# A change to a kernel

A Trainium2 kernel in raw Bass. Each change is traced through the code before it is run; then its result is given, and at the end why.

## The inputs

From the reference program:

~~~python
D_MODEL = 1024
BATCH = 1
SEQ = 256
DEPTH = 2
HEAD_DIM = 64
MOBA_HEADS = (D_MODEL // 2) // HEAD_DIM
MOBA_WIDTH = MOBA_HEADS * HEAD_DIM
DIFF_HEADS = (D_MODEL // 2) // (2 * HEAD_DIM)
DIFF_V_DIM = 2 * HEAD_DIM
DIFF_WIDTH = DIFF_HEADS * DIFF_V_DIM
MIX_WIDTH = MOBA_WIDTH + DIFF_WIDTH
IN_WIDTH = 3 * MOBA_WIDTH + 3 * DIFF_WIDTH
MOBA_BLOCK = 256
MOBA_TOPK = 3
MOBA_Q_CHUNK = 64
DENSE_Q_BLOCK = 128
ROPE_THETA = 500000.0
ROPE_DIM = HEAD_DIM // 4
D_FF = -(-(8 * D_MODEL) // (3 * 256)) * 256
N_MOD = 6
EPS = 1e-6
N_MEM = 256
D_MIX = D_MODEL
SB_HEADS = 8
SB_HEAD_DIM = (D_MIX // 2) // SB_HEADS
SB_WIDTH = SB_HEADS * SB_HEAD_DIM
SB_BLOCK = 128
RET_HEADS = 4
RET_HEAD_DIM = (D_MIX // 2) // RET_HEADS
RET_WIDTH = RET_HEADS * RET_HEAD_DIM
RET_CHUNK = 128
ROPE_BASE = 10000.0
IN_COLS = 3 * SB_WIDTH + 4 * RET_WIDTH
XA_HEADS = 4
XA_HEAD_DIM = D_MODEL // XA_HEADS
PEER_HEADS = 8
PEER_NKEYS = 128
PEER_N_EXPERTS = PEER_NKEYS * PEER_NKEYS
PEER_DQ = 256
def setup_inputs(seed=0):
    out = dict(first_inputs(seed))
    for name, value in second_inputs(seed + 1).items():
        if name != "x":
            out[name + "_2"] = value
    return out
def setup_inputs(seed=0):
    import zlib
    import numpy as np
    out = dict(_drawn_inputs(seed))
    spreads = {}
    factors = {'norm_mix': 3.203,
     'moba_q_norm': 5.181,
     'moba_k_norm': 5.237,
     'moba_out_norm': 3.075,
     'diff_q_norm': 4.977,
     'diff_k_norm': 4.772,
     'diff_subln': 3.96,
     'norm_ffn': 3.014,
     'mix_norm_2': 3.706,
     'sb_norm_2': 4.706,
     'ret_norm_2': 6.039,
     'xa_norm_2': 8.0,
     'mem_norm_2': 8.0,
     'peer_norm_2': 10.475,
     'final_norm_2': 31.993}
    for name, (base, spread) in spreads.items():
        noise = np.random.default_rng([zlib.crc32(name.encode()), seed]).standard_normal(out[name].shape)
        drawn = base * np.exp(spread * noise) if base else spread * noise
        out[name] = __import__('jax').numpy.asarray(drawn.astype(out[name].dtype))
    for name, factor in factors.items():
        out[name] = (out[name] * factor).astype(out[name].dtype)
    return out
~~~

## The kernel

This version passes the check below. Parts that the changes do not touch are left out, as marked.

~~~python
import math
from contextlib import ExitStack
import numpy as np
import concourse.bass as bass
from concourse import mybir
P = 128
F32 = mybir.dt.float32
F32R = mybir.dt.float32r
U32 = mybir.dt.uint32
BF16 = mybir.dt.bfloat16
F16 = mybir.dt.float16
I32 = mybir.dt.int32
# ... lines 13 to 17 left out
DEPTH = 2
FF = 2816
EPS = 1e-6
UN = 2048
# ... lines 22 to 32 left out
    def mark(self, key):
        self.n += self.by
        if not self.known:
            self.value[key] = self.n
        return self.sem, self.by
    def at(self, key):
        return self.sem, self.value[key] if self.known else 1
    def has(self, key):
        return key in self.value
# ... lines 42 to 50 left out
    def wait_ge(self, sem, value):
        if self.past.get(sem, 0) < value:
            self.past[sem] = value
            self.e.wait_ge(sem, value)
class Banks:
    def __init__(self):
        self.where, self.held, self.turn = {}, {}, 0
    def rewind(self):
        self.held, self.turn = {}, 0
    def take(self, key, b):
        if b is None:
            b = 4 + self.turn % 4
            self.turn += 1
        before = self.held.get(b)
        self.held[b] = key
        self.where[key] = b
        return b, before
class Gates:
    def __init__(self):
        self.n, self.made = 0, []
# ... lines 71 to 73 left out
        done, self.made = self.made, list(range(self.n, min(32, self.n + k)))
        self.n += len(self.made)
        return done, self.made
def lists(a):
    def wunits(name, l, n):
        return [("w", a[name][l, i]) for i in range(n)]
    def munits(l, c):
        return [("m", a["wmod"][l, c, k], l, c, k) for k in range(8)]
# ... lines 82 to 88 left out
    def first_mixer(l, after, ms):
        kv = wunits("wkv", l, 8)
        o = []
        for i, w in enumerate(wunits("win", l, 12) + kv[4:] + (kv[:4] if l else []) + wunits("wout", l, 4)):
            o.append(w)
            for _ in range(after.count(i)):
                o.append(ms.pop(0))
        return o
    units = []
    ffn = []
    for l in range(DEPTH):
        g = [(("w", a["wgate"][l, i]), ("w", a["wup"][l, i]), ("w", a["wdown"][l, i])) for i in range(11)]
        o = [g[0][0], g[0][1]]
        for i in range(1, 11):
            o += [g[i][0], g[i][1], g[i - 1][2]]
# ... lines 104 to 112 stand in the diff
        units += wunits("wo", l, 4) + wunits("pwq", l, 8) + wunits("pu", l, 64)
        units += wunits("pv", l, 64)
    return units
def program(nc, a, out):
# ... lines 117 to 124 left out
    def at(name, off, n, dt):
        return nc.alloc_sbuf_tensor_at(name, [P, n], dt, offset=base + off)
# ... lines 127 to 129 left out
    HTH = at("hth", 57344, UN, F32R)
    HTL = at("htl", 65536, UN, F32R)
# ... lines 132 to 136 left out
    MTH = at("mth", 73728 + 4 * 28672, 2048, F32R)
    MTL = at("mtl", 73728 + 4 * 30720, 2048, F32R)
    SM = at("small", 204800, 2000, F32)
# ... lines 140 to 142 left out
    bank = [ctx.enter_context(nc.psum_tensor(f"bank{i}", [P, 512], F32)) for i in range(8)]
    banks = Banks()
    def psum(key):
        return bank[banks.where.get(key, 0)]
    def ag(o, n):
        return AG[:, o:o + n]
# ... lines 149 to 158 left out
    COND = SM[:, 1160:1168]
# ... lines 160 to 162 left out
    ONES = SM[:, 1272:1274]
    NHALF = SM[:, 1368:1400]
# ... lines 165 to 172 stand in the diff
    ROWG = ag(8192, 512)
    CS = ag(8704, 64)
# ... lines 175 to 179 left out
    TMP = ag(11264, 2048)
    ROPE = ag(10496, 512)
    PRQ, PRV, QKT, PR, PTR, OO = 13312, 17408, 19456, 23552, 25088, 26624
# ... lines 183 to 193 left out
    units = lists(a)
    place_of = [u for u, x in enumerate(units) if x[0] == "w"]
# ... lines 196 to 214 left out
    ends = {("mix1", l): first["wout", l] + 3 for l in range(DEPTH)}
    ends.update({("ffn", l): first["ffn", l] + 32 for l in range(DEPTH)})
    ends.update({("mix2", l): first["wout2", l] + 3 for l in range(DEPTH)})
    ends.update({("x", l): first["wo", l] + 3 for l in range(DEPTH)})
# ... lines 219 to 228 stand in the diff
    d_x = [signal(f"in_x{t}", 16) for t in range(2)]
    d_mem = [signal(f"in_mem{t}", 16) for t in range(2)]
    d_raw = [signal(f"in_raw{i}", 16) for i in range(NRAW + 2)]
    d_kout = signal("k_out", 16)
    d_kvout = [signal(f"kv_out{l}", 16) for l in range(DEPTH)]
# ... lines 234 to 237 left out
    unit, hi_read, turned, scored, valued, modsum, gated = (signal(x) for x in (
        "pe_unit", "pe_hi_read", "pe_turned", "pe_scored", "pe_valued", "pe_modsum", "pe_gated"))
    hi, took_a, squared, part_hi, a_set, a_soft = (signal(x) for x in (
        "act_hi", "act_took", "act_squared", "act_part_hi", "act_setup", "act_soft"))
    lo, took_v, part_lo, mac, v_set, normal, v_soft, roped_v, top, hot = (signal(x) for x in (
# ... lines 243 to 248 left out
    def landed(on, u):
        _, i, n = order_of[u]
# ... lines 251 to 255 left out
    def normed(on, name, q):
        on.wait_ge(*(part_lo if name[0] in ("mix1", "ffn") else took_v).at((*name, q)))
# ... lines 258 to 260 left out
    def moved(on, l, c):
        if c:
            on.wait_ge(*took_v.at(("mc", l, 1)))
        on.wait_ge(*took_v.at(("mc", l, c)))
# ... lines 265 to 270 left out
    def y_done(on, stage, i):
        on.wait_ge(*unit.at(ends[stage] if i == 3 else ("y", *stage, i)))
# ... lines 273 to 288 left out
    def tensor(e, on):
        used = [0]
        def clear(key, b=None):
            b, held = banks.take(key, b)
            if took_a.has(held):
                on.wait_ge(*took_a.at(held))
# ... lines 295 to 311 stand in the diff
        def a_unit(key, H, L, ready, between=None, b=None):
            k = take()
            b = clear(key, b)
            h, w = whi(k).rearrange("p (k n) -> p k n", k=8), wlo(k).rearrange("p (k n) -> p k n", k=8)
            o = [bank[b][:, n * 256:(n + 1) * 256] for n in range(2)]
            c = [slice(n * 128, (n + 1) * 128) for n in range(2)]
            for n in range(2):
                for q in range(8):
                    if n == 0 and q % 2 == 0:
                        ready(q // 2)
                    e.matmul(o[n], h[:, q, c[n]], H[:, q * 256:(q + 1) * 256], start=n == 0 and q == 0, stop=False,
                             skip_group_check=True)
                    m = e.matmul(o[n], h[:, q, c[n]], L[:, q * 256:(q + 1) * 256], start=False, stop=False,
                                 skip_group_check=True)
                if n == 0 and between is not None:
                    between()
            m.then_inc(*hi_read.mark(k))
            on.wait_ge(*lo.at(k))
            for n in range(2):
                for q in range(8):
                    m = e.matmul(o[n], w[:, q, c[n]], H[:, q * 256:(q + 1) * 256], start=False, stop=q == 7,
# ... lines 333 to 340 stand in the diff
            h, w = whi(k).rearrange("p (k n) -> p k n", k=4), wlo(k).rearrange("p (k n) -> p k n", k=4)
            for pair in range(2):
                ready(2 * half + pair)
                for t in range(2):
                    for q in (2 * pair, 2 * pair + 1):
                        o = (half * 4 + q) * 256 + t * 128
                        e.matmul(psum(keys[t])[:, :], H[:, o:o + 128], h[:, q, :], start=half == 0 and q == 0,
                                 stop=False, skip_group_check=True)
                        m = e.matmul(psum(keys[t])[:, :], L[:, o:o + 128], h[:, q, :], start=False, stop=False,
# ... lines 350 to 359 left out
            m.then_inc(*unit.mark(k))
        def c_unit(stage, H, L, o, opens, closes, ready):
# ... lines 362 to 376 left out
            def low(i):
# ... lines 378 to 381 left out
                if i == 3:
                    m.then_inc(*unit.mark(k))
                elif closes:
                    m.then_inc(*unit.mark(("y", *stage, i)))
# ... lines 386 to 407 left out
        def turn_all(name, src, dg):
            on.wait_ge(*normal.at((*name, "diag")))
            for q in range(4):
                turn(name, q, src, dg)
        def first_mixer(l):
# ... lines 413 to 423 stand in the diff
                    on.wait_ge(*roped_v.at((l, n, "rope")))
                    for c in range(4):
                        m = e.transpose(bank[b][:, c * 128:(c + 1) * 128],
                                        ag(PRQ + n * 1024 + t * 512 + c * 128, 128), IDN)
# ... lines 428 to 434 stand in the diff
                    for q in range(4):
# ... lines 436 to 442 stand in the diff
                on.wait_ge(*took_a.at(("qt", l, nq, 1)))
                on.wait_ge(*took_a.at(("qt", l, nq + 1, 1)))
# ... lines 445 to 467 left out
            def values(i):
# ... lines 469 to 478 left out
                e.matmul(bank[o + 1][:, c:c + d], pt[:, 256:384], v[1], start=False, stop=True).then_inc(
# ... lines 480 to 491 left out
            def fill(f):
                if f < 4:
                    def ready(q):
# ... lines 495 to 497 left out
                    b_unit([("V", l, f // 2, t) for t in range(2)], MTH, MTL, f % 2, ready, b=(2, 3),
                           between=None if l else lambda: step(f * n + 1))
                else:
                    a_unit(("K", l, f - 4), MTH, MTL, lambda q: normed(on, ("m", l), q), lambda: step(f * n),
# ... lines 502 to 504 left out
            n = 2 if l else 3
            for f in range(8 if l else 4):
# ... lines 507 to 512 stand in the diff
            turn(name, q, ag(o, 2048), None)
        def project(name, stage, o):
            for i in range(4):
                c_unit(stage, HTH, HTL, i * 512, i == 0, i == 3, lambda: normed(on, name, i))
                if i == 1:
                    out_part(name, o, 2)
# ... lines 519 to 524 stand in the diff
            for i in range(11):
                a_unit(("g", l, i), HTH, HTL, lambda q: normed(on, name, q))
                a_unit(("u", l, i), HTH, HTL, lambda q: normed(on, name, q))
# ... lines 528 to 530 left out
        def second_mixer(l):
            name = ("mix2", l)
            turn_all(name, XA, DG[0])
            def ready(q):
# ... lines 535 to 556 left out
            def stick_values(h):
# ... lines 558 to 567 left out
                e.matmul(bank[1][:, o], w[:, 256:384], v[1], start=False, stop=True).then_inc(*valued.mark(("sb", l, h)))
# ... lines 569 to 580 left out
            def retention_values(h):
# ... lines 582 to 591 left out
                e.matmul(bank[3][:, o], w[:, 256:384], v[1], start=False, stop=True).then_inc(*valued.mark(("ret", l, h)))
# ... lines 593 to 624 left out
        def cross(l):
# ... lines 626 to 660 left out
            def project(h):
                c_unit(name, MTH, MTL, h * 512, h == 0, h == 3, lambda: on.wait_ge(*took_v.at(("xo", l, h))))
# ... lines 663 to 682 left out
        def peer(l):
            name = ("peer", l)
            turn_all(name, XA, DG[0])
            def ready(q):
# ... lines 687 to 701 left out
            def gate(half, g):
# ... lines 703 to 706 left out
                on.wait_ge(*hot.at((l, half, g)))
# ... lines 708 to 710 left out
                m.then_inc(*gated.mark((l, half, g)))
            plan = Gates()
            for u in range(64):
# ... lines 714 to 725 left out
                def between():
# ... lines 727 to 730 left out
            for v in range(64):
# ... lines 732 to 738 left out
                c_unit(name, HTH, HTL, (v % 2) * 512, v == 0, v == 63, lambda: on.wait_ge(*part_lo.at(("w", l, v))))
# ... lines 740 to 746 left out
    def scalar(e, on):
        at, used = [0], [0]
        def upto(k):
            while at[0] <= min(k, total - 1):
                j = at[0]
                at[0] += 1
                u = place_of[j]
                landed(on, u)
                if j >= NSP:
                    on.wait_ge(*hi_read.at(j - NSP))
                    on.wait_ge(*lo.at(j - NSP))
                e.activation(whi(j), slot[u][0], ACT.Copy).then_inc(*hi.mark(j))
        def take():
            k = used[0]
            used[0] += 1
            upto(k + 1)
            return k
# ... lines 764 to 797 left out
        def copy(dst, key, ready):
            ready()
            e.copy(dst, psum(key)[:, :]).then_inc(*took_a.mark(key))
        def head_squares(name, os, sqs, ready):
            for t in range(2):
                ready(t)
                e.activation(sqs[t], os[t], ACT.Square).then_inc(*a_soft.mark((*name, "sq", t)))
        def softmax(key, spans, scales, dst, st):
            on.wait_ge(*v_soft.at((*key, "nb")))
            for i, (c0, c1) in enumerate(spans):
# ... lines 808 to 813 stand in the diff
                turn_scaled((*name, q), g, HTH, lambda: on.wait_ge(*unit.at(last_h[0])))
        last_h = [0]
        def first_mixer(l):
# ... lines 817 to 820 left out
            def query(n):
                for t in range(2):
# ... lines 823 to 826 left out
                    dst = ag(QKT + n * 1024, 1024).rearrange("p (c t n) -> p c t n", c=4, t=2)[:, :, t]
                    e.activation(dst, psum(key)[:, :].rearrange("p (c n) -> p c n", c=4), ACT.Copy,
# ... lines 829 to 835 stand in the diff
                    for q in range(4):
                        turn_scaled(("m", l, q), COLS[:, l * 64 + 48:l * 64 + 56], MTH, since)
# ... lines 838 to 840 left out
                for t in range(2):
                    key = ("q", l, nb, t)
                    on.wait_ge(*unit.at(k))
                    if nb < 4:
# ... lines 845 to 847 left out
                        e.activation(TMP[:, t * 512:(t + 1) * 512], psum(key)[:, :], ACT.Square).then_inc(
# ... lines 849 to 851 left out
                    e.copy(dst, psum(key)[:, :]).then_inc(*took_a.mark(key))
# ... lines 853 to 865 left out
            def turn_weights(i):
# ... lines 867 to 871 left out
                e.copy(ag(PTR + (i % 4) * 384, 384), psum(key)[:, 0:384]).then_inc(*took_a.mark(key))
            n = 2 if l else 3
            def filled(f):
                on.wait_ge(*unit.at(first["kv", l] + f))
                on.wait_ge(*turned.at(("qt", l, 3, 1)))
                if f >= 4:
                    key = ("K", l, f - 4)
                    e.copy(ag(PRQ + (f - 4) * 512, 512), psum(key)[:, :]).then_inc(*took_a.mark(key))
                    return
                for t in range(2):
                    key = ("V", l, f // 2, t)
# ... lines 883 to 898 stand in the diff
                if i >= 14:
# ... lines 900 to 906 stand in the diff
                since()
                on.wait_ge(*d_kout.at(0))
# ... lines 909 to 914 stand in the diff
            take()
            last_h[0] = take()
        def feed_forward(l):
            name = ("ffn", l)
            def since():
                fence(on, name)
            squares(name, 0, XA, XN[:, 0:1024], lambda i: (since(), added(on, prior[name], i)))
            turn_moved(name, l, 2, lambda: on.wait_ge(*unit.at(last_h[0])))
# ... lines 923 to 926 left out
            for i in range(11):
                k = take()
                upto(k + 2)
                on.wait_ge(*unit.at(k))
# ... lines 931 to 938 left out
                if i >= 2:
                    on.wait_ge(*unit.at(down_of(l, i - 2)))
# ... lines 941 to 945 left out
        def second_mixer(l):
# ... lines 947 to 950 left out
            for q in range(4):
                turn_scaled((*name, q), gcols(l, 0), HTH, lambda: on.wait_ge(*unit.at(last_h[0])))
# ... lines 953 to 970 left out
            for i in range(14):
                k = take()
                on.wait_ge(*unit.at(k))
# ... lines 974 to 978 left out
                elif 6 <= i < 10:
# ... lines 980 to 982 left out
                    e.copy(ag(RT + (i % 2) * 1024, 512), psum(key)[:, :]).then_inc(*took_a.mark(key))
# ... lines 984 to 992 left out
                if i == 11:
                    for t in range(2):
                        key = ("ov", l, t)
                        on.wait_ge(*valued.at(("sb", l, 7)))
                        e.copy(os[t][:, 0:512], psum(key)[:, :]).then_inc(*took_a.mark(key))
# ... lines 998 to 1002 left out
            for t in range(2):
                key = ("ov", l, 2 + t)
                on.wait_ge(*valued.at(("ret", l, 3)))
                e.copy(os[t][:, 512:1024], psum(key)[:, :]).then_inc(*took_a.mark(key))
# ... lines 1007 to 1013 left out
        def cross(l):
# ... lines 1015 to 1018 left out
            for q in range(4):
                turn_scaled((*name, q), gcols(l, 2), HTH, lambda: on.wait_ge(*unit.at(last_h[0])))
            def query(h):
                k = take()
                key = ("xq", l, h)
                on.wait_ge(*unit.at(k))
                since()
                e.copy(ag(QTX + h * 512, 512), psum(key)[:, :]).then_inc(*took_a.mark(key))
# ... lines 1027 to 1029 left out
            def turn_weights(h):
# ... lines 1031 to 1035 left out
                e.copy(ag(PTB + (h % 2) * 512, 512), psum(key)[:, :]).then_inc(*took_a.mark(key))
            def values(h):
# ... lines 1038 to 1040 left out
                e.activation(MTH[:, h * 512:(h + 1) * 512], psum(key)[:, :], ACT.Copy).then_inc(*took_a.mark(key))
# ... lines 1042 to 1061 left out
        def peer(l):
# ... lines 1063 to 1066 left out
            for q in range(4):
                turn_scaled((*name, q), gcols(l, 4), HTH, lambda: on.wait_ge(*unit.at(last_h[0])))
# ... lines 1069 to 1072 left out
            for i in range(9):
                if i < 8:
                    k = take()
                    key = ("pq", l, i)
                    on.wait_ge(*unit.at(k))
                    since()
                    e.copy(ag(QT + i * 512, 512), psum(key)[:, :]).then_inc(*took_a.mark(key))
                if i:
# ... lines 1081 to 1083 left out
                    e.copy(ag(SC + (i - 1) * 512, 512), psum(key)[:, :]).then_inc(*took_a.mark(key))
            for u in range(64):
# ... lines 1086 to 1089 left out
                on.wait_ge(*unit.at(k))
# ... lines 1091 to 1094 left out
            def split_weights(v):
                if v < 64:
                    on.wait_ge(*took_v.at(("hot", l, v // 32, 31)))
                    on.wait_ge(*unit.at(mm1 if v < 2 else mm1 + v - 1))
# ... lines 1099 to 1106 left out
        squares(("m", 0), 1, MEM, ag(10240, 1024), lambda i: on.wait_ge(*d_mem[i // 2].at(0)))
        on.wait_ge(*v_set.at("angle"))
        e.activation(ag(8992, 32), ag(8928, 32), ACT.Sin).then_inc(*a_set.mark("sin"))
# ... lines 1110 to 1120 stand in the diff
            if i == 1:
                squares(("mix1", 0), 0, XA, XN[:, 0:1024], lambda i: on.wait_ge(*d_x[i // 2].at(0)))
        for l in range(DEPTH):
            first_mixer(l)
            feed_forward(l)
        for l in range(DEPTH):
# ... lines 1127 to 1130 left out
    def vector(e, on):
        at, used = [0], [0]
        def upto(k):
            while at[0] < len(units) and (k >= total or at[0] <= place_of[k]):
                u = at[0]
                at[0] += 1
                if units[u][0] == "w":
                    j = number[u]
                    on.wait_ge(*hi.at(j))
                    if j >= NSP:
                        on.wait_ge(*unit.at(j - NSP))
                    e.tensor_tensor(wlo(j), slot[u][0], whi(j).bitcast(F32), ALU.subtract).then_inc(*lo.mark(j))
                else:
                    modulate(u, *units[u][2:])
        def modulate(u, l, c, k):
            r, co = slot[u][0], COND[:, k:k + 1]
# ... lines 1147 to 1164 stand in the diff
            on.wait_ge(*d_cols.at(0))
            e.tensor_tensor(dst, psum(key)[:, 0:16], dst, ALU.add).then_inc(
                *(took_v.mark(key) if c == 1 else normal.mark(key)))
            if c != 1:
                g = COLS[:, l * 64 + 4 * c:l * 64 + 4 * c + 8]
                scale = shifts(l, c)[1]
                on.wait_ge(*normal.at(key))
                e.scalar_tensor_tensor(scale, scale, 1.0, g, ALU.add, ALU.mult).then_inc(*took_v.mark(key))
# ... lines 1173 to 1180 stand in the diff
            c = 16 * slot_
            on.wait_ge(*squared.at((*name, 3)))
            e.scalar_tensor_tensor(ST[:, c + 4:c + 6], ST[:, c:c + 4:2], EPS, ST[:, c + 1:c + 4:2], ALU.add,
                                   ALU.add).then_inc(*normal.mark((*name, "sum")))
# ... lines 1185 to 1203 left out
        def turn_moved(name, l, c2, free):
            bias, scale = shifts(l, c2)
            for q in range(4):
                key = (*name, q)
                if q % 2 == 0:
# ... lines 1209 to 1211 left out
                    for k in range(2):
                        c = 2 * q + k
                        e.tensor_scalar(TMP[:, c * 256:(c + 1) * 256], psum(key)[:, k * 256:(k + 1) * 256],
                                        scale[:, c:c + 1], bias[:, c:c + 1], ALU.mult, ALU.add).then_inc(
# ... lines 1216 to 1218 left out
        def add(stage, gate):
            late = []
            for i in range(4):
                key = ("y", *stage, i)
                xs = ag((i // 2) * 1024 + (i % 2) * 512, 512)
                y_done(on, stage, i)
                if gate is None:
                    e.tensor_tensor(xs, psum(key)[:, :], xs, ALU.add).then_inc(*took_v.mark(key))
                    continue
                l, c, g = gate
                on.wait_ge(*d_gate.at((l, c)))
                e.tensor_tensor(TMP[:, i * 512:(i + 1) * 512], psum(key)[:, :], g[:, (i % 2) * 512:(i % 2 + 1) * 512],
                                ALU.mult).then_inc(*took_v.mark(key))
            for i in (2, 3) if gate is not None else ():
                xs = ag(1024 + (i % 2) * 512, 512)
                on.wait_ge(*took_v.at(("y", *stage, i)))
                e.tensor_tensor(xs, TMP[:, i * 512:(i + 1) * 512], xs, ALU.add).then_inc(*normal.mark((*stage, "x", i)))
        def head_sums(name, sqs, n, d, col):
            ss = ST[:, col:col + 2 * n]
            for t in range(2):
                on.wait_ge(*a_soft.at((*name, "sq", t)))
                e.tensor_reduce(ss[:, t * n:(t + 1) * n], sqs[t].rearrange("p (n d) -> p n d", n=n), X,
                                ALU.add).then_inc(*normal.mark((*name, "ss", t)))
            on.wait_ge(*normal.at((*name, "ss", 1)))
            e.tensor_scalar(ss, ss, 1.0 / d, EPS, ALU.mult, ALU.add).then_inc(*normal.mark((*name, "mean square")))
# ... lines 1244 to 1263 left out
        def out_parts(name, l, qs):
            g = COLS[:, l * 64 + 16:l * 64 + 24] if name[0] == "o1" else gcols(l, 1)
            for q in qs:
                rest((*name, q), g, HTH, HTL)
        def first_mixer(l):
# ... lines 1269 to 1271 left out
                if l:
                    fence(on, name)
# ... lines 1274 to 1279 stand in the diff
                rs = ST[:, c + 16:c + 32]
                q = ag(PRQ + n * 1024, 1024).rearrange("p (t n d) -> p t n d", t=2, n=8)
                ra, rb = (TMP[:, 1024 + 256 * i:1280 + 256 * i].rearrange("p (t n d) -> p t n d", t=2, n=8)
# ... lines 1283 to 1306 left out
                e.tensor_tensor(q[:, :, :, 0:16], ra, rb, ALU.add).then_inc(*roped_v.mark((l, n, "rope")))
            for nb in range(6):
# ... lines 1309 to 1315 left out
                if nb < 4:
# ... lines 1317 to 1319 left out
                    for t in range(2):
                        on.wait_ge(*squared.at(("q", l, nb, t)))
                        e.tensor_reduce(ss[:, t * 8:(t + 1) * 8], v8(TMP[:, t * 512:(t + 1) * 512]), X,
                                        ALU.add).then_inc(*roped_v.mark((l, nb, "ss", t)))
                    on.wait_ge(*roped_v.at((l, nb, "ss", 1)))
                    e.tensor_scalar(ss, ss, 1.0 / 64, EPS, ALU.mult, ALU.add).then_inc(*normal.mark(("q", l, nb)))
            spans = ((0, 128), (128, 384))
            def score(i):
                def ready():
# ... lines 1329 to 1341 left out
            def combine(i):
                h = i - 8
                p, p2 = ag(PR + (i % 4) * 384, 384), XN[:, 512 + (i % 2) * 384:512 + (i % 2 + 1) * 384]
                st = 88 + 12 * h
                sm = ST[:, st:st + 12].rearrange("p (m t j) -> p m t j", m=2, t=2)[:, :, :, 2]
                ri = ST[:, 136 + 4 * h:140 + 4 * h].rearrange("p (m t) -> p m t", m=2)
                on.wait_ge(*took_a.at(("s", l, 2, 2 * h + 1)))
                e.reciprocal(ri, sm).then_inc(*v_soft.mark(("w", l, i, 0)))
                on.wait_ge(*v_soft.at(("w", l, i, 0)))
                on.wait_ge(*v_set.at("nlam"))
                e.tensor_scalar(ri[:, 1], ri[:, 1], NLAM[:, l:l + 1], None, ALU.mult).then_inc(
                    *v_soft.mark(("w", l, i, 1)))
                on.wait_ge(*v_soft.at(("w", l, i, 1)))
                for j, (c0, c1) in enumerate(spans):
                    e.tensor_scalar(p2[:, c0:c1], p2[:, c0:c1], ri[:, 1, j:j + 1], None, ALU.mult).then_inc(
                        *v_soft.mark(("w", l, i, 2)))
                on.wait_ge(*v_soft.at(("w", l, i, 2)))
                for j, (c0, c1) in enumerate(spans):
                    e.scalar_tensor_tensor(p[:, c0:c1], p[:, c0:c1], ri[:, 0, j:j + 1], p2[:, c0:c1], ALU.mult,
                                           ALU.add).then_inc(*v_soft.mark(("w", l, i)))
            os = [ag(OO + t * 1024, 1024) for t in range(2)]
            n = 2 if l else 3
# ... lines 1364 to 1373 stand in the diff
                    on.wait_ge(*took_a.at(("s", l, 0, 7)))
                    e.reciprocal(ri, sm).then_inc(*v_soft.mark(("ri", l)))
# ... lines 1376 to 1384 left out
                    head_sums(("o1", l, 0), [TMP[:, 0:512], TMP[:, 512:1024]], 8, 64, 168)
                if i == 11:
# ... lines 1387 to 1394 stand in the diff
            out_parts(("o1", l), l, (2, 3))
            take()
            take()
            add(name, (l, 0, GR[l][:, 0:1024]))
        def feed_forward(l):
            name = ("ffn", l)
# ... lines 1401 to 1406 stand in the diff
                if i < 10:
                    upto(k + 2)
            for i in range(11):
                k = take()
                upto(k + 2)
                k = take()
                upto(k + 2)
                hd = ag(PR + 1024 + (i % 2) * 512, 512)
                on.wait_ge(*unit.at(k))
# ... lines 1416 to 1427 left out
        def second_mixer(l):
# ... lines 1429 to 1443 left out
            for i in range(14):
                take()
                if 2 <= i < 10:
# ... lines 1447 to 1453 left out
                    e.scalar_tensor_tensor(w[:, 384:768], psum(key)[:, 0:384], 0.0, w[:, 0:384], ALU.max,
                                           ALU.add).then_inc(*took_v.mark(key))
# ... lines 1456 to 1467 left out
            for t in range(2):
                on.wait_ge(*took_a.at(("ov", l, 2 + t)))
                e.tensor_reduce(mu[:, t * 4:t * 4 + 4], ov[t], X, ALU.add).then_inc(*normal.mark(("o2", l, "sum")))
            on.wait_ge(*normal.at(("o2", l, "sum")))
# ... lines 1472 to 1479 left out
            for t in range(2):
                e.tensor_tensor(ov[t], ov[t], rs[:, t * 4:(t + 1) * 4].unsqueeze(2).broadcast_to([P, 4, 128]),
                                ALU.mult).then_inc(*normal.mark(("o2", l, "unit", t)))
            for t in range(2):
                on.wait_ge(*normal.at(("o2", l, "unit", t)))
# ... lines 1485 to 1493 left out
        def cross(l):
# ... lines 1495 to 1500 left out
            def score(h):
                def ready():
# ... lines 1503 to 1515 left out
            def values(h):
# ... lines 1517 to 1519 left out
                e.tensor_tensor(MTL[:, sl], psum(key)[:, :], MTH[:, sl].bitcast(F32), ALU.subtract).then_inc(
# ... lines 1521 to 1552 left out
        def select_head(l, h):
            def candidates(t):
# ... lines 1555 to 1559 left out
                e.tensor_tensor(cand.rearrange("p (a b) -> p a b", a=16), v0, v1, ALU.add).then_inc(
# ... lines 1561 to 1574 left out
        def select_slots(l, t):
# ... lines 1576 to 1583 left out
            def red(w):
                on.wait_ge(*p_mul.at((l, "pick", t, w)))
                e.tensor_reduce(ag(II + (t * 3 + w) * 128, 128), ag((E1, E2)[w], 2048).rearrange(
                    "p (s a) -> p s a", s=128), X, ALU.add).then_inc(*top.mark((l, "red", t, w)))
# ... lines 1588 to 1725 left out
        def angles():
# ... lines 1727 to 1743 left out
            e.tensor_scalar(v1[:, :, 0], v0[:, :, 0], 1.0 / (2 * math.pi), 0.25, ALU.mult, ALU.add).then_inc(*done())
            e.tensor_scalar(v1[:, :, 1], v0[:, :, 1], 1.0 / (2 * math.pi), None, ALU.mult).then_inc(*done())
            wait()
            e.tensor_scalar(w1, w1, ROUND, None, ALU.add).then_inc(*done())
            wait()
            e.tensor_scalar(w1, w1, -ROUND, None, ALU.add).then_inc(*done())
            for c in (C1, C2, C3):
                wait()
                e.scalar_tensor_tensor(w0, w1, -c, w0, ALU.mult, ALU.add).then_inc(*done())
            wait()
            e.tensor_scalar(v0[:, :, 0], v0[:, :, 0], math.pi / 2, None, ALU.add).then_inc(*done())
# ... lines 1755 to 1775 left out
        def lambda_sums():
# ... lines 1777 to 1782 left out
            e.tensor_reduce(LS, LP.rearrange("p (a d) -> p a d", a=4), X, ALU.add).then_inc(*v_set.mark("lam"))
        def lambdas():
            on.wait_ge(*a_set.at("lam"))
            on.wait_ge(*d_cols.at(0))
            for l in range(2):
# ... lines 1788 to 1791 left out
                e.tensor_scalar(NLAM[:, l:l + 1], NLAM[:, l:l + 1], -li, None, ALU.add).then_inc(*v_set.mark("nlam"))
# ... lines 1793 to 1795 left out
        e.memset(ONES, 1.0).then_inc(*v_set.mark("ones"))
# ... lines 1797 to 1827 left out
    def gpsimd(e, on):
        def inverse(name, slot_):
            c = 16 * slot_
            on.wait_ge(*v_set.at("ones"))
            on.wait_ge(*normal.at((*name, "sum")))
# ... lines 1833 to 1837 left out
        def add(stage):
            for i in range(2):
                xs = ag(i * 512, 512)
                on.wait_ge(*took_v.at(("y", *stage, i)))
                e.tensor_tensor(xs, TMP[:, i * 512:(i + 1) * 512], xs, ALU.add).then_inc(*p_add.mark((*stage, "x", i)))
        def first_mixer(l):
            if l:
                inverse(("mix1", l), 0)
            for nb in range(4):
                c = 40 + 32 * (nb % 2)
                on.wait_ge(*normal.at(("q", l, nb)))
                e.tensor_tensor(ST[:, c + 16:c + 32], ST[:, c:c + 16], NHALF[:, 0:16], ALU.pow).then_inc(
                    *inv.mark(("q", l, nb)))
            head_inverse(("o1", l, 0), 8, 168)
            head_inverse(("o1", l, 1), 4, 200)
            add(("mix1", l))
# ... lines 1854 to 1856 left out
        def second_mixer(l):
            inverse(("mix2", l), 0)
            sinc, cosc = ag(CST + 512, 512), ag(CST, 512)
            def rotary(i):
# ... lines 1861 to 1870 left out
                e.tensor_tensor(dst, dst, m2, ALU.add).then_inc(*p_mul.mark(("r", l, i)))
# ... lines 1872 to 1908 left out
    def sync(e, on):
        at, used = [0], [0]
        def fetch(order, i, n):
# ... lines 1912 to 1914 left out
            if i >= n:
# ... lines 1916 to 1918 left out
                else:
                    on.wait_ge(*mac.at(units[x][2:]))
            e.dma_start(slot[u][0], units[u][1]).then_inc(*d_raw[slot[u][1]].mark(u))
        def upto(k):
            while at[0] < len(units) and (k >= total or at[0] <= place_of[k]):
                u = at[0]
                at[0] += 1
                order, i, n = order_of[u]
                fetch(order, i + n, n)
        def gate_out(l, c):
            g = l * 48 + (16 if c == 1 else 40)
            on.wait_ge(*took_v.at(("mc", l, c)))
            e.dma_start(gate_rows[2 * l + c - 1].rearrange("(q p) -> p q", p=P), MODC[:, g:g + 8],
                        allow_slow_non_contiguous=True).then_inc(
                *d_gout.mark((l, c)))
        def gate_in(l, c):
            on.wait_ge(*d_gout.at((l, c)))
            e.dma_start(GR[l][:, (c - 1) * 1024:c * 1024], gate_rows[2 * l + c - 1].partition_broadcast(P)).then_inc(
                *d_gate.mark((l, c - 1)))
        def take():
# ... lines 1939 to 1948 stand in the diff
                e.dma_start(dst[:, t * 1024:(t + 1) * 1024], src[t * P:(t + 1) * P, :]).then_inc(*done[t].mark(key))
        def first_mixer(l):
            if l == 0:
                for _ in range(4):
# ... lines 1953 to 1963 stand in the diff
            else:
                on.wait_ge(*took_a.at(("V", l, 1, 1)))
                e.dma_start(kv_scratch[l][:, 2048:4096], ag(PRQ + 2048, 2048)).then_inc(*d_kvout[l].mark(l))
            for _ in range(2):
                take()
        def feed_forward(l):
            if l == 0:
                fence(on, ("ffn", l))
                on.wait_ge(*d_kvout[0].at(0))
# ... lines 1973 to 1980 stand in the diff
            on.wait_ge(*d_kout.at(0))
            on.wait_ge(*d_kvout[l].at(l))
            e.dma_start(ag(KT, 4096), kv_scratch[l]).then_inc(*d_kv.mark(l))
            for _ in range(14):
                take()
            upto(used[0] + 1)
            for _ in range(4):
                take()
        def peer(l):
# ... lines 1990 to 1995 left out
            e.dma_start(ag(KY, 2048), a["keys"][l]).then_inc(*d_keys.mark(l))
            for _ in range(8 + 64 + 7):
                k = take()
            on.wait_ge(*unit.at(k - 3))
# ... lines 2000 to 2063 left out
def lay_out(v):
    v = {k: np.asarray(x) for k, x in v.items()}
    L = DEPTH
# ... lines 2067 to 2124 left out
~~~

## The check

Each version is built for the chip and then run in the instruction-level simulator with its race detector on. The run must end, and the outputs must be finite and agree with the reference within bounds. A version can fail by a data race, a semaphore race, a deadlock, NaN or inf, wrong values, a read of memory that it has not written, or a refusal by the build. The simulator fills memory that was never written with NaN and refuses most reads of bytes that still belong to an earlier tile.

## Change 1, to the kernel above

~~~diff
--- before.py
+++ after.py
@@ -104,9 +104,9 @@
         ffn.append(o + [g[10][2]])
     m0, k0 = munits(0, 0), wunits("wkv", 0, 8)
     units += [m0[0], m0[1], k0[0], m0[2], k0[1], m0[3], m0[4], k0[2], m0[5], m0[6], m0[7], k0[3]]
-    units += first_mixer(0, [0, 2, 4, 6, 8, 9, 10, 11, 13, 13, 14, 14, 15, 15, 16, 17], munits(0, 1) + munits(0, 2))
+    units += first_mixer(0, [0, 1, 3, 4, 6, 7, 9, 10, 11, 12, 12, 13, 13, 14, 17, 18], munits(0, 1) + munits(0, 2))
     units += ffn[0][0:1] + spread(ffn[0][1:], munits(1, 0) + munits(1, 1))
-    units += first_mixer(1, [2, 5, 8, 11, 13, 15, 17, 19], munits(1, 2)) + ffn[1]
+    units += first_mixer(1, [3, 8, 11, 12, 13, 14, 15, 21], munits(1, 2)) + ffn[1]
     for l in range(DEPTH):
         units += [wunits("win2", l, 14)[i] for i in (0, 2, 1, 3, *range(4, 14))] + wunits("wout2", l, 4)
         units += wunits("wq", l, 4)
@@ -165,8 +165,9 @@
     ST = SM[:, 1400:1880]
     QS, QN = ST[:, 224:256], ST[:, 256:288]
     DG = [SM[:, 256:512], SM[:, 512:768]]
-    MACC = ag(6144, 2048)
     GR = [ag(2048 + 2048 * l, 2048) for l in range(DEPTH)]
+    MACC = {(l, c): GR[1] if (l, c) in ((0, 2), (1, 1)) else ag(6144, 2048) for l in range(DEPTH) for c in range(3)}
+    held = {(0, 1): (0, 0), (1, 0): (0, 1), (1, 1): (0, 2), (1, 2): (1, 0)}
     SIDE = [ag(13312, UN), ag(15360, UN)]
     XA = ag(0, 2048)
     MEM = ag(19456, 2048)
@@ -219,10 +220,6 @@
     ends.update({("peer", l): first["pv", l] + 63 for l in range(DEPTH)})
     chain = [("mix1", 0), ("ffn", 0), ("mix1", 1), ("ffn", 1)] + [(x, l) for l in range(DEPTH) for x in ("mix2", "x", "peer")]
     before = {x: ends[y] for x, y in zip(chain[1:] + ["end"], chain)}
-    jobs = {}
-    for u, x in enumerate(units):
-        if x[0] == "m" and x[4] == 7 and x[2:4] != (0, 0):
-            jobs[sum(p < u for p in place_of) + 1] = x[2:4]
     d_const, d_cols, d_c1, d_pos, d_rowg, d_lam, d_gfin = (
         signal(f"in_{x}", 16) for x in ("const", "cols", "c1", "pos", "rowg", "lam", "gfin"))
     d_gout, d_gate = signal("gate_out", 16), signal("gate_in", 16)
@@ -295,17 +292,15 @@
             if took_v.has(held):
                 on.wait_ge(*took_v.at(held))
             return b
-        def modulation(l, c, low):
+        def modulation(l, c):
             on.wait_ge(*mac.at((l, c, 7)))
             on.wait_ge(*v_set.at("ones"))
-            b = clear(("mc", l, c), 0 if low else None)
+            b = clear(("mc", l, c), None if l or c else 0)
             for q in range(16):
-                m = e.matmul(bank[b][:, q:q + 1], MACC[:, q * 128:(q + 1) * 128], ONES[:, 0:1], start=True, stop=True)
+                m = e.matmul(bank[b][:, q:q + 1], MACC[l, c][:, q * 128:(q + 1) * 128], ONES[:, 0:1], start=True, stop=True)
             m.then_inc(*modsum.mark((l, c)))
-        def take(low=False):
+        def take():
             k = used[0]
-            if k in jobs:
-                modulation(*jobs[k], low)
             used[0] += 1
             on.wait_ge(*hi.at(k))
             return k
@@ -333,8 +328,8 @@
                                  skip_group_check=True)
             m.then_inc(*unit.mark(k))
             return k
-        def b_unit(keys, H, L, half, ready, low=False, b=(None, None), between=None):
-            k = take(low)
+        def b_unit(keys, H, L, half, ready, b=(None, None), between=None):
+            k = take()
             if half == 0:
                 for t in range(2):
                     clear(keys[t], b[t])
@@ -413,11 +408,15 @@
             name = ("mix1", l)
             if l == 0:
                 turn_all(("m", 0), MEM, DG[1])
-                for i in range(4):
+                for i in range(3):
                     a_unit(("K", 0, i), MTH, MTL, lambda q: normed(on, ("m", 0), q))
-            turn_all(name, XA, DG[0])
-            if l == 0:
-                modulation(0, 0, True)
+                turn_all(name, XA, DG[0])
+                modulation(0, 0)
+                a_unit(("K", 0, 3), MTH, MTL, lambda q: normed(on, ("m", 0), q))
+            else:
+                modulation(1, 0)
+                modulation(1, 1)
+                turn_all(name, XA, DG[0])
             def turn_query(n):
                 for t in range(2):
                     b = clear(("qt", l, n, t), (n * 2 + t) % 4)
@@ -428,7 +427,7 @@
                     m.then_inc(*turned.mark(("qt", l, n, t)))
             for nb in range(6):
                 keys = [("q", l, nb, t) for t in range(2)]
-                b_unit(keys, HTH, HTL, 0, lambda q: normed(on, name, q), True)
+                b_unit(keys, HTH, HTL, 0, lambda q: normed(on, name, q))
                 if l and nb == 2:
                     for t in range(2):
                         on.wait_ge(*d_mem[t].at(l))
@@ -436,7 +435,7 @@
                         turn(("m", l), q, MEM, DG[1], q)
                 if nb >= 3:
                     turn_query(nb - 3)
-                b_unit(keys, HTH, HTL, 1, lambda q: normed(on, name, q), True)
+                b_unit(keys, HTH, HTL, 1, lambda q: normed(on, name, q))
             turn_query(3)
             def scores(nq, hs):
                 of = [bank[clear(("s", l, nq, h))] for h in hs]
@@ -507,6 +506,8 @@
                 fill(f)
             for i in range(16 if l else 11, 16):
                 step(i)
+            if l == 0:
+                modulation(0, 1)
             project(("o1", l), ("mix1", l), OO)
         def out_part(name, o, q):
             on.wait_ge(*normal.at((*name, "scaled", q // 2)))
@@ -519,6 +520,7 @@
                     out_part(name, o, 3)
         def feed_forward(l):
             name = ("ffn", l)
+            modulation(l, 2)
             turn_all(name, XA, DG[0])
             def down(i):
                 c_unit(name, HIDH, HIDL, (i % 2) * 512, i == 0, i == 10, lambda: on.wait_ge(*part_lo.at(("hid", l, i))))
@@ -808,6 +810,10 @@
                 nb, sm = ST[:, st + 3 * i + 1:st + 3 * i + 2], ST[:, st + 3 * i + 2:st + 3 * i + 3]
                 e.activation(dst[:, c0:c1], psum(key)[:, c0:c1], ACT.Exp, bias=nb, scale=scales[i],
                              accum_out=sm).then_inc(*took_a.mark(key))
+        def memory_key(k, i):
+            key = ("K", 0, i)
+            on.wait_ge(*unit.at(k))
+            e.copy(ag(OO + i * 512, 512), psum(key)[:, :]).then_inc(*took_a.mark(key))
         def out_parts(name, l, qs):
             g = COLS[:, l * 64 + 16:l * 64 + 24] if name[0] == "o1" else gcols(l, 1)
             for q in qs:
@@ -829,7 +835,11 @@
                                  scale=GQ[:, l * 4 + n:l * 4 + n + 1]).then_inc(*took_a.mark(key))
             if l:
                 squares(name, 0, XA, XN[:, 0:1024], lambda i: (since(), added(on, prior[name], i)))
+            if l == 0:
+                k = take()
             turn_moved(name, l, 0, lambda: l and on.wait_ge(*unit.at(last_h[0])))
+            if l == 0:
+                memory_key(k, 3)
             for nb in range(6):
                 take()
                 if l and nb == 2:
@@ -883,16 +893,14 @@
                     e.copy(ag(PRQ + 2048 + t * 1024 + f // 2 * 512, 512), psum(key)[:, :]).then_inc(*took_a.mark(key))
             os = [ag(OO + t * 1024, 1024) for t in range(2)]
             for i in range(16):
-                if i == 11:
-                    filled(5 if l else 3)
+                if i in ((3, 7, 9, 11, 13) if l else (5, 11)):
+                    filled(i // 2 if l else i // 3)
                 if i < 12:
                     score(i)
                 if i % n == 0 and i // n < (8 if l else 4):
                     take()
                 if 2 <= i < 14:
                     turn_weights(i - 2)
-                if i in ((3, 7, 9, 13) if l else (5,)):
-                    filled(i // n)
                 if i == 10:
                     head_squares(("o1", l, 0), [o[:, 0:512] for o in os], [TMP[:, 0:512], TMP[:, 512:1024]],
                                  lambda t: on.wait_ge(*took_v.at(("o", l, t))))
@@ -900,7 +908,6 @@
                     out_parts(("o1", l), l, (i - 14,))
             if l:
                 filled(7)
-            upto(used[0] + 1)
             for t in range(2):
                 key = ("o", l, 2 + t)
                 on.wait_ge(*valued.at(("o", l, 11)))
@@ -909,6 +916,7 @@
                 e.copy(os[t][:, 512:1024], psum(key)[:, :]).then_inc(*took_a.mark(key))
             head_squares(("o1", l, 1), [o[:, 512:1024] for o in os], [TMP[:, 1024:1536], TMP[:, 1536:2048]],
                          lambda t: on.wait_ge(*took_a.at(("o", l, 2 + t))))
+            upto(used[0] + 1)
             take()
             take()
             out_parts(("o1", l), l, (2, 3))
@@ -1110,11 +1118,8 @@
         upto(0)
         for q in range(4):
             turn_scaled(("m", 0, q), COLS[:, 48:56], MTH, lambda: on.wait_ge(*d_cols.at(0)))
-        for i in range(4):
-            k = take()
-            key = ("K", 0, i)
-            on.wait_ge(*unit.at(k))
-            e.copy(ag(OO + i * 512, 512), psum(key)[:, :]).then_inc(*took_a.mark(key))
+        for i in range(3):
+            memory_key(take(), i)
             if i == 0:
                 on.wait_ge(*v_set.at("lam"))
                 e.activation(ST[:, 32:36], ST[:, 32:36], ACT.Exp).then_inc(*a_set.mark("lam"))
@@ -1147,18 +1152,13 @@
             landed(on, u)
             if k == 0:
                 on.wait_ge(*a_set.at("cond"))
-                prev = {(0, 0): None, (0, 1): (0, 0), (0, 2): (0, 1), (1, 0): (0, 2), (1, 1): (1, 0), (1, 2): (1, 1)}[l, c]
-                if prev is not None:
-                    columns(*prev)
-                e.tensor_scalar(MACC, r, co, None, ALU.mult).then_inc(*mac.mark((l, c, k)))
+                if (l, c) in held:
+                    on.wait_ge(*modsum.at(held[l, c]))
+                e.tensor_scalar(MACC[l, c], r, co, None, ALU.mult).then_inc(*mac.mark((l, c, k)))
                 return
             on.wait_ge(*mac.at((l, c, k - 1)))
-            e.scalar_tensor_tensor(MACC, r, co, MACC, ALU.mult, ALU.add).then_inc(*mac.mark((l, c, k)))
-        made = set()
+            e.scalar_tensor_tensor(MACC[l, c], r, co, MACC[l, c], ALU.mult, ALU.add).then_inc(*mac.mark((l, c, k)))
         def columns(l, c):
-            if (l, c) in made:
-                return
-            made.add((l, c))
             key = ("mc", l, c)
             dst = MODC[:, l * 48 + c * 16:l * 48 + c * 16 + 16]
             on.wait_ge(*modsum.at((l, c)))
@@ -1173,8 +1173,6 @@
         def take():
             k = used[0]
             used[0] += 1
-            if k in jobs:
-                columns(*jobs[k])
             upto(k + 1)
             return k
         def inverse(name, slot_):
@@ -1274,6 +1272,8 @@
             if l:
                 diag(name, 0, since)
             columns(l, 0)
+            if l:
+                columns(1, 1)
             turn_moved(name, l, 0, lambda: None)
             def rope(n):
                 c = 40 + 32 * (n % 2)
@@ -1364,10 +1364,10 @@
             for i in range(16):
                 if i < 12:
                     score(i)
+                if 9 <= i <= 12:
+                    combine(i - 1)
                 if i % n == 0 and i // n < (8 if l else 4):
                     take()
-                if 9 <= i <= 12:
-                    combine(i - 1)
                 if i == 10:
                     sm = ST[:, 40:88].rearrange("p (h t j) -> p h t j", h=8, t=2)[:, :, :, 2]
                     ri = ST[:, 152:168].rearrange("p (h t) -> p h t", h=8)
@@ -1387,8 +1387,10 @@
                     head_scale(("o1", l, 0), [o[:, 0:512] for o in os], 8, 64, 168)
                 if i >= 14:
                     out_parts(("o1", l), l, (i - 14,))
+            head_sums(("o1", l, 1), [TMP[:, 1024:1536], TMP[:, 1536:2048]], 4, 128, 200)
+            if l == 0:
+                columns(0, 1)
             upto(used[0] + 1)
-            head_sums(("o1", l, 1), [TMP[:, 1024:1536], TMP[:, 1536:2048]], 4, 128, 200)
             head_scale(("o1", l, 1), [o[:, 512:1024] for o in os], 4, 128, 200)
             take()
             take()
@@ -1401,6 +1403,7 @@
             def since():
                 fence(on, name)
             diag(name, 0, since)
+            columns(l, 2)
             turn_moved(name, l, 2, lambda: None)
             def down(i):
                 k = take()
@@ -1939,10 +1942,6 @@
             k = used[0]
             used[0] += 1
             upto(k + 1)
-            if k - 1 in jobs and jobs[k - 1][1]:
-                gate_out(*jobs[k - 1])
-            if k - 3 in jobs and jobs[k - 3][1]:
-                gate_in(*jobs[k - 3])
             return k
         def halves(dst, src, done, key):
             for t in range(2):
@@ -1953,11 +1952,19 @@
                     take()
                 on.wait_ge(*took_a.at(("K", 0, 3)))
                 e.dma_start(kv_scratch[0][:, 0:2048], ag(OO, 2048)).then_inc(*d_kout.mark(0))
-            for _ in range(20 if l else 16):
+            for i in range(20 if l else 16):
                 take()
+                if l and i == 3:
+                    gate_out(1, 1)
+                if l and i == 6:
+                    gate_in(1, 1)
             upto(used[0] + 1)
-            for _ in range(2):
-                take()
+            take()
+            if l == 0:
+                gate_out(0, 1)
+            take()
+            if l == 0:
+                gate_in(0, 1)
             if l:
                 on.wait_ge(*took_a.at(("K", l, 3)))
                 e.dma_start(kv_scratch[l], ag(PRQ, 4096)).then_inc(*d_kvout[l].mark(l))
@@ -1973,8 +1980,12 @@
                 fetch(side, 0, 2)
                 fetch(side, 1, 2)
                 halves(MEM, a["mem"], d_mem, 1)
-            for _ in range(33):
+            for i in range(33):
                 upto(take() + 2)
+                if i == 3:
+                    gate_out(l, 2)
+                if i == 6:
+                    gate_in(l, 2)
         def second_mixer(l):
             fence(on, ("mix2", l))
             e.dma_start(ag(CST, 2816), a["const2"]).then_inc(*d_k2.mark(l))
~~~

### Trace

1. Hunks in order.
 - Unit list: the m units of (0,1), (0,2) and (1,2) move among the weights.
 - MACC becomes a dict: (0,2) and (1,1) use `GR[1]` = ag 4096..6143, the rest 6144..8191. `held` is new and `jobs` goes.
 - PE: `modulation` becomes an explicit call, bank 0 for (0,0), else rotating 4..7. `b_unit` loses `low`.
 - PE mixer: K3 of layer 0 comes after `modulation(0, 0)`; layer 1 opens with (1,0), (1,1); (0,1) precedes the o1 projection; (l,2) opens feed_forward.
 - ACT: `memory_key` is split out; `filled` moves to the top of the trip; `upto(used[0] + 1)` moves after the squares.
 - DVE: `columns` calls become explicit; `combine` precedes `take`; `head_sums` precedes `upto`.
 - SP: gate_out and gate_in are placed explicitly.

2. MACC lifetimes. The 6144 buffer serves (0,0), (0,1), (1,0), (1,2). `held` makes (0,1) wait on modsum (0,0), (1,0) on (0,1), and (1,2) on (1,0). In `GR[1]`, (1,1) waits on modsum (0,2). modsum is incremented by the last of the 16 matmuls, and the Trainium skill's TensorE page says matmuls complete in program order, so all the reads are over. Closed by `on.wait_ge(*modsum.at(held[l, c]))`.

3. Does the row DMA into GR[1] race with MACC? `gate_in(1, 1)` waits d_gout, `gate_out(1, 1)` waits took_v of mc(1,1), and `columns(1, 1)` waits modsum (1,1). So every MACC write and read precedes the DMA. (0,2) in GR[1] ends earlier still. The printed uses of GR[0] (2048..4095) do not touch 4096..6143. The setup lines that might use 4096..6143 are left out.

4. Can DVE stall on m(0,1,0) before modsum (0,0)? Weights 0..3 are K, and win index 0 is k=4. m(0,1,0) sits between k=4 and k=5, so it is reached by `upto(5)`, that is, the take of k=4. `columns(0, 0)` comes before that take, and it already waits on modsum (0,0). PE reaches `modulation(0, 0)` after three K units and `turn_all`. m0[7] stands before k0[3], so mac (0,0,7) needs only `upto(3)`. No cycle.

5. K3 start. DVE `upto(4)` needs hi(4), which ACT issues in its take of k=3. That take is placed before ACT's `turn_moved`: `if l == 0: k = take()`. If it came after, ACT would wait for scales from `columns(0, 0)` while DVE waited for hi(4); as placed it does not. hi(4) itself waits on hi_read and lo of 4−NSP, NSP being unprinted; units 0..2 run on PE before the turns, so any NSP of two or more works.

6. K3 bank. If `turn` uses the rotation (its body is left out), the memory turns take 4,5,6,7, K0..K2 take 4,5,6, the mix1 turns take 7,4,5,6, and K3 takes 7. It then waits for mix1 q=0 to be taken by DVE or ACT, which needs `columns(0, 0)` and so modsum, already issued ahead of K3. The q keys then take 4,5 and 6,7; bank 7 waits on ACT's `memory_key(k, 3)`, which precedes the nb loop. Bank 0 next goes to `turn_query(0)`, whose `clear` waits on mc(0,0). Closed.

7. SP and K3. SP takes k=0..3, then waits took_a K(0,3). Refills through place_of[4] need lo(4), which DVE gives without K3. K3's weights and all of m(0,0) are already fetched.

8. `modulation(0, 1)`: the last m(0,1) is after index 10, so mac is done by the take of index 10. It runs after the steps. DVE does `head_sums`, then `columns(0, 1)`, then `upto(21)`. ACT does the o copies and squares before its own `upto(21)`, so `head_sums` gets its input without DVE's lo(21). The o copies need valued(11), from PE steps before the modulation, and d_kout, from SP's store after K(0,3). No cycle. SP's `gate_out(0, 1)` follows its take of k=20; SP's refill waits on lo(21), issued by DVE after columns, with hi(21) from ACT free of SP's later work.

9. (0,2): m units go to index 18, before feed_forward; DVE's takes of the four wout units cover them. `modulation(0, 2)` leads feed_forward and `columns(l, 2)` follows `diag`, before `turn_moved`. The fourth turn lands in the modulation's bank and waits mc(0,2), which is marked before the turns are evacuated. In layer 1, (1,2)'s last unit follows index 21, and the take of index 21 gives `upto(22)`. (1,2,0) after index 3 waits modsum (1,0), first thing on PE in that mixer.

10. Layer 1 opening: m(1,0), m(1,1) are spread in ffn[0]; (1,1,0) waits modsum (0,2) at the head of PE's feed_forward, so ordered. Banks: b, b+1 for the two, then turns b+2, b+3, b, b+1; the last two wait mc(1,0) and mc(1,1), and both `columns` precede `turn_moved`.

11. `filled` moved up. Old ACT already did `filled(5)` or `filled(3)` at the top of i=11. PE unit f there holds back steps up to i−1=10. The new entries keep the offset: layer 0 i=5, f=1 (steps 3,4); layer 1 i=3,7,9,13 with f=1,3,4,6. Does unit f need score(i) or turn_weights(i−2) of the same trip? The body of `step` is left out; at i=13 turn_weights(10) is already done, as turn_weights(8) was at i=11. A residual risk here, since those lines are unprinted. Weight readiness: ACT's take of f−1 has already made hi(f).

12. `combine` before `take`. At layer 1 i=10, combine(9) waits ACT's exp of score 9, behind `filled(4)`, which needs lo of f=4, issued by DVE's take at i=6. At i=12, combine(11) waits behind `filled(5)`, whose lo came from the take at i=8; its step 10 wants combine(8), done at i=9. Layer 0's i=9 likewise needs only score 8. No cycle.

13. Semaphores d_gout and d_gate. With two transfers in flight on one semaphore, a DMA count below their total would be ambiguous, as the Trainium skill's DMA page warns. Each gate_in waits its gate_out before the next gate_out is issued. The next gate_in needs a later `columns`, which DVE issues after the `add` that waited on the previous d_gate. Closed.

14. Values: MACC operands keep shape and dtype, and modulation writes one column per start=True matmul, so clearing bits harms nothing. K3 reads MTH/MTL before any layer 1 rewrite, and kout still waits for K3. `head_sums` covers the same TMP slices. Scalar stages still wait `moved`.

15. Weighing: the riskiest new access is accumulating in GR[1], closed by the modsum wait and the gate_out chain; the riskiest ordering is the earlier `filled`, supported by the i=11 precedent. No printed line yields a failure, so the version is expected to pass.

Verdict before the run: it passes the check (chance of passing: 73 in 100).

### Result

The version passed the check. It also gave the right result on a Trainium2 chip.

## Why change 1 passed

A near version deadlocked:

~~~text
DeadlockException: Deadlock detected!
simulate(): machine quiescent with 63 timeline(s) still parked — deadlock:
  core 0 I-115: parked on SemWait { wait: SyncWait { sync_type: semaphore, id: 140, ant_name: Some("act_took"), wait_mode: sem_ge_imm, wait_value: Some(16), wait_reg: None }, receive_overhead_ns: 0 }
  core 0 I-1182: parked on SemWait { wait: SyncWait { sync_type: semaphore, id: 146, ant_name: Some("dve_took"), wait_mode: sem_ge_imm, wait_value: Some(11), wait_reg: None }, receive_overhead_ns: 8 }
[cut]
~~~

From that version to this one:

~~~diff
--- before.py
+++ after.py
@@ -296,5 +296,5 @@
             on.wait_ge(*mac.at((l, c, 7)))
             on.wait_ge(*v_set.at("ones"))
-            b = clear(("mc", l, c))
+            b = clear(("mc", l, c), None if l or c else 0)
             for q in range(16):
                 m = e.matmul(bank[b][:, q:q + 1], MACC[l, c][:, q * 128:(q + 1) * 128], ONES[:, 0:1], start=True, stop=True)
~~~

The place that could most easily have broken is the bank of the first modulation sum. PE runs `turn_all(name, XA, DG[0])` and then `modulation(0, 0)`. If the turns, whose body is left out, draw from the rotation, the memory turns take banks 4 to 7, K0 to K2 take 4, 5, 6, and the mix1 turns take 7, 4, 5, 6. A rotating modulation would then get bank 7, still held by mix1's first turn. `clear` would wait until that turn is taken. Taking it needs `columns(0, 0)`, which waits on modsum (0,0), signalled by the matmuls behind that very `clear`: a cycle.

`b = clear(("mc", l, c), None if l or c else 0)` breaks it, because nothing earlier holds bank 0. The replaced code did the same through `modulation(0, 0, True)`.

The near version differs only by `b = clear(("mc", l, c))` and deadlocks. The message names no engine for its waits, `act_took` at 16 and `dve_took` at 11. In `turn_moved` DVE reads the even turns, q=0 among them, out of PSUM, so the `dve_took` wait can be PE in that `clear`; the `act_took` wait can be an engine stuck behind the cycle, such as SP waiting for `("K", 0, 3)`, which ACT copies only after its `turn_moved`. Later modulations precede the turns that depend on them, so rotation is safe there. The rule comes from the code: a producer may not wait for a bank whose release needs its own result.

The trace in hindsight. The forecast was right. Step 6 came nearest: its bank count, 7, 4, 5, 6 for the mix1 turns and 7 for K3, recounts correctly, and it saw that releasing bank 7 needs `columns(0, 0)`. It applied this only to K3 and never asked why `modulation(0, 0)` needs bank 0. Step 15 weighed the risk elsewhere, at "accumulating in GR[1]" and the earlier `filled`; no run contradicts those two points, but the near run shows that this modulation's bank choice alone decides between a pass and a deadlock. Steps 9 and 10 recount correctly for the later modulations. Steps 5 and 6 rested on unprinted lines, NSP and `turn`; step 11 on the unprinted body of `step`, and step 3 on unprinted setup lines. The pass settles those doubts for this build, and the run on the chip gave the right result.

To carry over. When a PSUM result is computed between transposes and the engines that evacuate them, check which earlier tile holds its bank, and whether releasing that tile needs the result itself.
